# A change to a kernel

A Trainium2 kernel in raw Bass. Each change is traced through the code before it is run; then its result is given, and at the end why.

## The inputs

From the reference program:

~~~python
D_MODEL = 1024
BATCH = 1
SEQ = 256
DEPTH = 1
HG_HEADS = 8
HG_KEY_DIM = 128
HG_VAL_DIM = D_MODEL // HG_HEADS
HG_KEY = HG_HEADS * HG_KEY_DIM
HG_VAL = HG_HEADS * HG_VAL_DIM
HG_CHUNK = 64
SG_GROUPS = 8
SG_GROUP_DIM = 64
SG_WIDTH = SG_GROUPS * SG_GROUP_DIM
SG_CHUNK = 128
FFN_HIDDEN = ((8 * D_MODEL // 3 + 255) // 256) * 256
PLE_DIM = 256
EPS = 1e-6
IN_SPLITS = (HG_KEY, HG_KEY, HG_KEY, HG_VAL, HG_VAL, SG_WIDTH, SG_WIDTH, D_MODEL, D_MODEL)
N_IN = HG_KEY * 3 + HG_VAL * 2 + SG_WIDTH * 2 + D_MODEL * 2
DEPTH_2 = 2
N_MIXERS = 2
FOURIER_GROUPS = 4
FOURIER_GROUP_DIM = D_MODEL // FOURIER_GROUPS
RET_HEADS = 4
RET_QK_DIM = D_MODEL // RET_HEADS
RET_V_DIM = 2 * RET_QK_DIM
RET_CHUNK = 128
ROPE_BASE = 10000.0
D_FF = -(-8 * D_MODEL // (3 * 256)) * 256
_drawn_inputs = setup_inputs
def setup_inputs(seed=0):
    out = dict(first_inputs(seed))
    for name, value in second_inputs(seed + 1).items():
        if name != "x":
            out[name + "_2"] = value
    return out
def setup_inputs(seed=0):
    import zlib
    import numpy as np
    out = dict(_drawn_inputs(seed))
    spreads = {}
    factors = {'sg_b': 2.684,
     'sg_ln_b': 5.742,
     'b_ada_2': 6.359,
     'norm_mix_g_2': 8.0,
     'norm_ffn_g_2': 8.0,
     'final_norm_g_2': 2.824,
     'b_ada_final_2': 4.281}
    for name, (base, spread) in spreads.items():
        noise = np.random.default_rng([zlib.crc32(name.encode()), seed]).standard_normal(out[name].shape)
        drawn = base * np.exp(spread * noise) if base else spread * noise
        out[name] = __import__('jax').numpy.asarray(drawn.astype(out[name].dtype))
    for name, factor in factors.items():
        out[name] = (out[name] * factor).astype(out[name].dtype)
    return out
~~~

## The kernel

This version passes the check below. Parts that the changes do not touch are left out, as marked.

~~~python
from contextlib import ExitStack
import concourse.bass as bass
from concourse import mybir
F32 = mybir.dt.float32
F32R = mybir.dt.float32r
U8 = mybir.dt.uint8
ALU = mybir.AluOpType
ACT = mybir.ActivationFunctionType
AX = mybir.AxisListType
P = 128
S = 256
TT = S // P
D = 1024
KT = D // P
FF = 2816
HALF = 130
# ... lines 17 to 19 left out
RH = 4
RV = 512
EPS = 1e-6
TINY = 1.1754943508222875e-38
WARM = 18
RAW = 3
WS = 4
# ... lines 27 to 33 stand in the diff
NW = 0
for _name, _n in STAGES:
    W0[_name] = NW
    NW += _n
FIRST = 2
ADA_FIRST = 1
BANKS = 3
# ... lines 41 to 44 left out
ADA_TICKS += ffn_adas("ffn0") + [W0["down0"] + j for j in (1, 3, 5)]
ADA_TICKS += ffn_adas("ffn1") + [W0["down1"] + j for j in (1, 3)]
ADA_TICKS += [W0["rva"] + 1, W0["rva"] + 3, W0["rq"] + 1, W0["rq"] + 3, W0["rk"], W0["rvb"], W0["rvb"] + 2]
ADA_TICKS += [W0["rg"] + 5, W0["rg"] + 7] + [W0["ro"] + j for j in range(3)]
# ... lines 49 to 54 left out
def stream_order():
    order = [("w", w) for w in range(WS)]
    for w in range(NW):
        if w + WS < NW:
            order.append(("w", w + WS))
# ... lines 60 to 63 left out
AT_RAW = {c: n for n, c in enumerate(ORDER)}
# ... lines 65 to 67 left out
for _name, _n in [("mix_pre", 8), ("ffn_pre", 8), ("mix_g", 16), ("ffn_g", 16), ("fin_g", 8),
                  ("c", 8), ("gamma", 16), ("sg_b", 8), ("b_ada", 112)]:
    COLS[_name] = NCOL
    NCOL += _n
def plan_psum():
# ... lines 73 to 79 stand in the diff
        u += n
    jobs, release, split, counts, splits, k = {}, [], {}, {}, 0, 0
# ... lines 82 to 88 stand in the diff
             ("norm3", 4, "norm"), ("h1", GROUPS, "split"), ("rows1", 2, "row_copied"),
             ("norm4", 4, "norm"), ("sc", 4, "sc_read"), ("rows2", 2, "row_copied"),
             ("av", 8, "av_read"), ("ty", 8, "split"), ("norm5", 4, "norm"),
             ("h2", GROUPS, "split"), ("rows3", 2, "row_copied"), ("norm6", 4, "fin_read")]
    for name, n, kind in table:
        jobs[name] = k
        for _ in range(n):
            if kind in ("norm", "split"):
                split[k] = splits
                splits += 1
            half = (k - jobs[name]) % 2
            sem = {"norm": ("norm_read", "norm_act")[half], "fin_read": ("fin_read", "fin_act")[half],
                   "split": "lo_done"}.get(kind, kind)
            if kind == "split":
# ... lines 103 to 105 left out
                release.append((sem, counts[sem]))
            k += 1
    return use, jobs, release, split
USE, JOB, RELEASE, SPLIT = plan_psum()
# ... lines 110 to 116 stand in the diff
    return n + 1 + (PIECES - 1) * min(n + 1, FINE)
RQ = {}
NRQ = 0
for _name, _n in [("norm0", 2), ("ln", 2), ("pva", 2), ("pvb", 2), ("mix", 4), ("ffn", 2),
                  ("norm2", 2), ("norm3", 2), ("norm4", 2), ("av", 8), ("norm5", 2), ("norm6", 2)]:
    RQ[_name] = NRQ
    NRQ += _n
SS = {q: n + 1 for n, q in enumerate(RQ[name] + t for name, k in [
    ("norm0", 2), ("mix", 4), ("ffn", 2), ("norm2", 2), ("norm3", 2), ("norm4", 2), ("norm5", 2), ("norm6", 2)]
    for t in range(k))}
def program(nc, stream, x, pT, cols, rows, sg_wT, masks, ident, dft, rot, decay, outT):
    with ExitStack() as ctx:
        base = (nc.sbuf_base + 255) // 256 * 256
        def sb(name, kb, shape, dt=F32):
            return nc.alloc_sbuf_tensor_at(name, shape, dt, offset=int(base + kb * 1024))
# ... lines 132 to 134 left out
        ht = [sb("ht_hi", 96, [P, KT, S], F32R), sb("ht_lo", 104, [P, KT, S], F32R)]
        gt = [sb("gt_hi", 112, [P, FT, S], F32R), sb("gt_lo", 134, [P, FT, S], F32R)]
        xres = sb("xres", 156, [P, TT, D])
        xn = sb("xn", 164, [P, TT, D])
        idn = sb("idn", 172, [P, P])
        ones_r = sb("ones", 172.5, [P, P], F32R)
        ones = ones_r[:].bitcast(F32)
        col = sb("col", 173, [P, NCOL])
        mod = sb("mod", 173.875, [P, 112])
        moda = sb("moda", 174.375, [P, 5, 8])
        lbt = sb("lbt", 174.75, [P, 5, 16])
        expo = sb("expo", 175.125, [P, 4])
        st = sb("st", 175.25, [P, NRQ, 3, 4])
# ... lines 148 to 174 left out
        prow = sb("prow", 185.25, [P, 2, D])
        praw = sb("praw", 193.25, [P, 2, S])
        pt = [sb("pt_hi", 195.25, [P, 2, S], F32R), sb("pt_lo", 197.25, [P, 2, S], F32R)]
# ... lines 178 to 183 left out
        grow = [sb("grow0", 201.25, [P, D]), sb("grow1", 197.25, [P, D])]
# ... lines 185 to 188 left out
        ar = sb("ar", 144, [P, RH, 2, S])
        yr = [sb("yr0", 164, [P, RH * RV]), sb("yr1", 88, [P, RH * RV])]
        gg = sb("gg", 185.25, [P, TT, RH * RV])
        dt = sb("dt", 88, [P, RH, 2, S])
# ... lines 193 to 198 stand in the diff
        warm = ctx.enter_context(nc.psum_tensor("warm", [P, 512], F32))
        sems = {}
        def sem(name):
            if name not in sems:
                sems[name] = ctx.enter_context(nc.semaphore(name))
            return sems[name]
# ... lines 205 to 209 left out
        w_used = sem("w_used")
        half_ready = sem("half_ready")
        evac = [sem("evac0"), sem("evac1")]
        tp_done = sem("tp_done")
# ... lines 214 to 220 left out
        rstd_done = sem("rstd_done")
        xn_done = sem("xn_done")
        x_ready = sem("x_ready")
# ... lines 224 to 227 left out
        x_again = [sem("x_again0"), sem("x_again1")]
        prow_in = sem("prow_in")
        p_in = sem("p_in")
# ... lines 231 to 252 left out
        pt_hi = sem("pt_hi")
        pt_done = sem("pt_done")
# ... lines 255 to 263 left out
        def colv(name, i, n=1):
            return col[:, COLS[name] + i:COLS[name] + i + n]
# ... lines 266 to 270 left out
        def wait_evac(eng, use):
            eng.wait_ge(evac[use % 2], use // 2 + 1)
# ... lines 273 to 276 left out
        def _(sp):
            sp.dma_start(xres[:, 0, :], x[:, 0, :]).then_inc(x_in[0], 16)
            sp.dma_start(idn[:], ident).then_inc(small_in, 16)
            sp.dma_start(xres[:, 1, :], x[:, 1, :]).then_inc(x_in[1], 16)
# ... lines 281 to 338 left out
        def _(pe):
# ... lines 340 to 342 left out
            def wait_chunk(w):
                pe.wait_ge(raw_done, pieces_done(AT_RAW["w", w]))
# ... lines 345 to 347 left out
            def claim(k):
                if k >= BANKS:
                    name, value = RELEASE[k - BANKS]
                    pe.wait_ge(sem(name), value)
# ... lines 352 to 393 left out
            def outer(w, n, use, src, k0=0, before={}, between={}, after={}):
                m = max(0, n - 4)
                order = [(c, t) for c in range(m) for t in range(TT)] + [(c, t) for t in range(TT) for c in range(m, n)]
                for c, t in order:
                    if (c, t) in before:
                        before[c, t]()
                    if t == 0:
                        wait_chunk(w + c)
                    if c == 0:
                        claim_pair(use + t)
                    for half in range(2):
                        if half and (c, t) in between:
                            between[c, t]()
                        for k in range(2):
                            for m, (a, b) in enumerate([(1, 0), (0, 0), (0, 1)]):
                                mm = pe.matmul(pair[(use + t) % 2][:, half, :], src(a, k0 + 2 * c + k, t),
                                               wsp[b][:, (w + c) % WS, k * D + half * 512:k * D + half * 512 + 512],
                                               start=(c == 0 and k == 0 and m == 0),
                                               stop=(c == n - 1 and k == 1 and m == 2))
                    if t == TT - 1:
                        mm.then_inc(w_used, 1)
                    elif c == n - 1:
                        mm.then_inc(half_ready, 1)
                    if (c, t) in after:
                        after[c, t]()
            def outer_by_halves(w, n, use, src, before, after, tail):
                def part(c, t, half):
                    for k in range(2):
                        for m, (a, b) in enumerate([(1, 0), (0, 0), (0, 1)]):
                            mm = pe.matmul(pair[(use + t) % 2][:, half, :], src(a, 2 * c + k, t),
# ... lines 424 to 426 left out
                for c in range(n - 4):
                    for t in range(TT):
# ... lines 429 to 435 left out
                        mm = part(c, t, 1)
                        if t:
                            mm.then_inc(w_used, 1)
                        if (c, t) in after:
                            after[c, t]()
                for c in range(n - 4, n):
# ... lines 442 to 445 left out
                    mm = part(c, 0, 1)
                mm.then_inc(half_ready, 1)
                for c in range(n - 4, n):
                    mm = part(c, 1, 0)
                mm.then_inc(last_half, 1)
                for c in range(n - 4, n):
                    part(c, 1, 1).then_inc(w_used, 1)
                    if c == n - 3:
                        tail()
            def tiles(a):
                return lambda part, k, t: a[part][:, k, t * P:(t + 1) * P]
            def turn(k, srcs):
                claim(k)
                for n, a in enumerate(srcs):
                    mm = pe.transpose(tp[k % BANKS][:, n * P:(n + 1) * P], a, idn[:])
                mm.then_inc(tp_done, 1)
            def turn_tile(name, src, t, ready, n):
                def go():
                    pe.wait_ge(ready, n)
                    for half in range(2):
                        turn(tile_job(name, t) + half,
                             [src[:, t, (4 * half + k) * P:(4 * half + k + 1) * P] for k in range(4)])
                return go
            def wait_split(name, n):
                pe.wait_ge(lo_done, SPLIT[JOB[name]] + n)
            def gate_rows(name, n_done, dg=dg):
                pe.wait_ge(dg_done, n_done)
                for half in range(2):
                    k = JOB[name] + half
                    claim(k)
                    for part in range(2):
                        mm = pe.matmul(tp[k % BANKS][:], ones_r[:],
                                       dg[part][:, 4 * half:4 * half + 4, :].rearrange("p a b -> p (a b)"),
                                       start=(part == 0), stop=(part == 1))
                    mm.then_inc(tp_done, 1)
# ... lines 481 to 483 left out
            def ffn(name, jobs, norm, split):
                turned_head(W0[name], USE[name], norm, split)
# ... lines 486 to 489 left out
            def down(name, jobs, after, tail=None):
                before = {(0, 0): lambda: wait_split(jobs, GROUPS - 2),
                          (GROUPS - 2, 0): lambda: wait_split(jobs, GROUPS - 1),
                          (GROUPS - 1, 0): lambda: wait_split(jobs, GROUPS)}
                after = {(0, 1): lambda: hidden(name.replace("down", "ffn"), jobs, GROUPS - 1), **after}
                if tail is None:
# ... lines 496 to 501 stand in the diff
                    wide_chunk(W0[name] + lv, USE[name] + lv // 2, lv % 2)
                    pe.wait_ge(hg_staged, 8 * half + lv + 1)
                    if lv == 0:
                        pe.wait_ge(hg_sk0, half + 1)
                    for s in range(2):
                        k = job + 2 * lv + s
                        claim(k)
                        for hd in range(HH):
                            mm = pe.matmul(tp[k % BANKS][:, hd * P:(hd + 1) * P], sk[:, hd, s * P:(s + 1) * P],
                                           sq[:, hd, s * P:(s + 1) * P], start=True, stop=True)
                        mm.then_inc(tp_done, 1)
            def across(half):
# ... lines 514 to 516 left out
                for s in range(2):
# ... lines 518 to 520 left out
                    for hd in range(HH):
                        mm = pe.matmul(tp[k % BANKS][:, hd * P:(hd + 1) * P], ks[:, hd, s * P:(s + 1) * P],
                                       qs[:, hd, (1 - s) * P:(2 - s) * P], start=True, stop=True)
                    mm.then_inc(tp_done, 1)
            def values(half):
                pe.wait_ge(sem("p_copied"), 16 * half + 16)
                pe.wait_ge(sem("off_copied"), 2 * half + 2)
                for t in range(TT):
                    k = JOB["pva" if half == 0 else "pvb"] + t
                    claim(k)
                    for hd in range(HH):
                        for s in range(2):
                            mm = pe.matmul(tp[k % BANKS][:, hd * P:(hd + 1) * P], at[:, s, hd, t * P:(t + 1) * P],
                                           vv[:, s, (HH * half + hd) * P:(HH * half + hd + 1) * P],
                                           start=(s == 0), stop=(s == 1))
                    mm.then_inc(tp_done, 1)
# ... lines 537 to 542 left out
            def first_part(c, t, after={}):
                n = SPLIT[tile_job("norm0", t, c)] + 1
                for k in range(4):
# ... lines 546 to 558 left out
                    mm = pe.matmul(out, ht[1][:, ki, tk], w_hi[:, c, wk], start=False, stop=(c == 1 and k == 3))
                    if k in after:
                        after[k]()
                if t == TT - 1:
                    mm.then_inc(w_used, 1)
# ... lines 564 to 577 left out
            for name in ("qa", "fa", "ba"):
                for c in range(2):
                    feat(W0[name] + c, USE[name], c)
                    if name == "ba" and c == 0:
                        pe.wait_ge(ln_done, 2)
                        pe.wait_ge(sgu_in, 48)
                        for t in range(TT):
                            k = JOB["sgu"] + t
                            claim(k)
                            for gr in range(8):
                                mm = pe.matmul(tp[k % BANKS][:, gr * 64:(gr + 1) * 64], sgw[:, gr, :],
                                               vg[:, t, gr * 64:(gr + 1) * 64], start=True, stop=True)
                            mm.then_inc(tp_done, 1)
# ... lines 591 to 605 left out
            outer(W0["wb"], 2, USE["wb"], lambda part, k, t: bt[part][:, t, k * P:(k + 1) * P],
                  after={(0, 0): lambda: across(1), (1, 0): lambda: values(1),
                         (0, 1): turn_tile("ta", zg, 0, a_out, 3)})
            outer(W0["wa"], 4, USE["wa"], tiles(gt),
                  before={(0, 0): lambda: wait_split("ta", 2), (0, 1): lambda: wait_split("ta", 4)},
                  after={(1, 0): turn_tile("ta", zg, 1, a_out, 4),
                         (0, 1): turn_tile("tm", ga, 0, merged, 1)})
            outer(W0["wout"], 4, USE["wout"], tiles(ht),
# ... lines 614 to 628 stand in the diff
                for gr in range(4):
                    k = JOB[name] + gr
                    claim(k)
                    for d in range(2):
                        for n, (a, b) in enumerate(passes(ht, cs)):
                            mm = pe.matmul(tp[k % BANKS][:, 0:2 * HALF].rearrange("p (a b) -> p a b", a=2),
# ... lines 635 to 637 left out
                    mm.then_inc(tp_done, 1)
            def tokens(name, t, groups):
                for gr in groups:
                    wait_split(name, gr + 1)
                    for m in range(2):
                        for part in range(2):
                            for o, (a, b) in enumerate(passes(tt, cs)):
                                mm = pe.matmul(mixed(gr)[:, m * S:(m + 1) * S],
# ... lines 646 to 649 left out
                    if t:
                        mm.then_inc(mix_done, 1)
            features("dft1", 0)
            wait_evac(pe, USE["pleg"])
            wait_evac(pe, USE["pleg"] + 1)
            tokens("dft1", 0, (0, 1))
            turn_tile("norm2", xn, 1, xn_done, 6)()
            tokens("dft1", 0, (2, 3))
            gate_rows("rows0", 1)
            wait_split("norm2b", 2)
            features("dft1b", 1)
            tokens("dft1b", 1, range(4))
            outer(W0["fo"], 4, USE["fo"], tiles(ht),
                  before={(c, 0): lambda c=c: pe.wait_ge(mix_lo, max(c + 1, 2)) for c in range(4)},
                  after={(1, 1): turn_tile("norm3", xn, 0, xn_done, 7)})
            ffn("ffn1", "h1", turn_tile("norm3", xn, 1, xn_done, 8), "norm3")
            down("down1", "h1", after={(4, 1): lambda: gate_rows("rows1", 2),
                                       (GROUPS - 3, 1): turn_tile("norm4", xn, 0, xn_done, 9)})
# ... lines 668 to 671 left out
            for c in range(4):
# ... lines 673 to 675 left out
                if c:
                    for hd in ((), (0,), (1, 2), (3,))[c]:
                        k = JOB["sc"] + hd
                        claim(k)
                        for s in range(2):
                            for d in range(2):
                                mm = pe.matmul(tp[k % BANKS][:, s * S:(s + 1) * S], kr[:, hd, d, s * P:(s + 1) * P],
                                               qr[:, hd, d, :], start=(d == 0), stop=(d == 1))
                        mm.then_inc(tp_done, 1)
# ... lines 685 to 689 left out
            for c in range(8):
# ... lines 691 to 695 left out
                if c < RH:
                    for t in range(TT):
                        k = JOB["av"] + 2 * c + t
                        claim(k)
                        for s in range(2):
                            mm = pe.matmul(tp[k % BANKS][:], ar[:, c, s, t * P:(t + 1) * P], vr[:, s, c * RV:(c + 1) * RV],
                                           start=(s == 0), stop=(s == 1))
                        mm.then_inc(tp_done, 1)
                elif c > RH:
                    turn_head(c - RH - 1)
            outer(W0["ro"], 8, USE["ro"], tiles(gt),
                  before={(0, 0): lambda: wait_split("ty", 2), (2, 0): lambda: wait_split("ty", 4),
                          (4, 0): lambda: wait_split("ty", 6), (6, 0): lambda: wait_split("ty", 8)},
                  after={(0, 1): lambda: turn_head(RH - 1), (5, 1): turn_tile("norm5", xn, 0, xn_done, 11)})
# ... lines 710 to 718 left out
        def _(act):
# ... lines 720 to 728 left out
            def tick(w):
                split_hi(w + WS)
            def pair_ready(w):
                at_least(act, w_used, w + 1)
# ... lines 733 to 741 left out
            def norm_squares(q, t, n_x):
                act.wait_ge(x_ready, n_x) if n_x else act.wait_ge(x_in[t], 16)
                sc.activation(xn[:, t, :], xres[:, t, :], ACT.Square, accum_out=st[:, q, 0, 0:1]).then_inc(ss_done, 1)
# ... lines 745 to 759 left out
            def norm_his(name, t, scale, shift=None):
                norm_hi(name, t, 0)
                norm_scaled(name, t, scale, shift, hb[:, (tile_job(name, t) + 1) % 2, :])
                norm_hi(name, t, 1)
            def post_squares(q, t, w, use, halves):
                if t == 0:
                    act.wait_ge(half_ready, halves)
                else:
                    pair_ready(w)
                sc.activation(xn[:, t, :].rearrange("p (a b) -> p a b", a=2), pair[(use + t) % 2][:], ACT.Square,
                              accum_out=st[:, q, 0, 0:1]).then_inc(ss_done, 1)
            def turned(k, dst, q, t):
                hi(k, dst[0][:, 4 * q:4 * q + 4, t * P:(t + 1) * P], _four(tp[k % BANKS][:], k))
            def turned_tile(name, dst, t):
                for q in range(2):
                    turned(JOB[name] + 2 * t + q, dst, q, t)
# ... lines 776 to 854 left out
            sc.activation(lbt[:, 1, :], lbt[:, 0, :], ACT.Exp).then_inc(lb_e, 1)
# ... lines 856 to 863 left out
            def head_gates(half):
                q, f, b = ("qa", "fa", "ba") if half == 0 else ("qb", "fb", "bb")
                tick(W0[q])
                if half:
                    act.wait_ge(tp_done, JOB["offa"] + 2)
# ... lines 869 to 871 left out
                sc.activation(qf[:], pair[USE[q] % 2][:].rearrange(as4, b=2), ACT.Silu).then_inc(evac[USE[q] % 2], 1)
                if half == 0:
                    act.wait_ge(crow_in, 16)
                    sc.activation(crow[:], crow[:], ACT.Silu).then_inc(ca_done, 1)
# ... lines 876 to 882 left out
                sc.activation(kf[:], pair[USE[f] % 2][:].rearrange(as4, b=2), ACT.Sigmoid, scale=-1.0).then_inc(evac[USE[f] % 2], 1)
# ... lines 884 to 890 left out
                sc.activation(kb[:], pair[USE[b] % 2][:].rearrange(as4, b=2), ACT.Sigmoid, scale=-1.0).then_inc(evac[USE[b] % 2], 1)
                tick(W0[b] + 1)
            def boundary(w, q, name, n_x, scale, shift):
                norm_squares(q, 0, n_x)
                tick(w - 3)
                tick(w - 2)
                norm_his(name, 0, scale, shift)
                tick(w - 1)
                norm_squares(q + 1, 1, n_x + 1)
                tick(w)
                norm_his(name, 1, scale, shift)
# ... lines 902 to 921 left out
            turned_tile("ta", gt, 0)
            tick(W0["wb"] + 1)
            turned_tile("ta", gt, 1)
            tick(W0["wa"])
            turned_tile("tm", ht, 0)
            tick(W0["wa"] + 1)
            tick(W0["wa"] + 2)
# ... lines 929 to 967 stand in the diff
            def dft_his(name, t, groups):
                for gr in groups:
                    k = JOB[name] + gr
                    act.wait_ge(tp_done, k + 1)
# ... lines 972 to 978 stand in the diff
                              ACT.Sigmoid).then_inc(evac[(USE["pleg"] + t) % 2], 1)
                if t:
                    dft_his("dft1", 0, (0, 1))
                norm_squares(RQ["norm2"] + t, t, 5 + t)
# ... lines 983 to 985 left out
                norm_his("norm2", t, moda[:, 0, :], mod[:, 0:8])
            gate_rows("rows0", grow[0])
# ... lines 988 to 990 left out
            def mix_his(groups):
                for gr in groups:
                    act.wait_ge(mix_done, gr + 1)
                    sc.activation(ht[0][:, 2 * gr:2 * gr + 2, :], mixed(gr).rearrange("p (a b) -> p a b", a=2),
                                  ACT.Copy).then_inc(mix_hi, 1)
# ... lines 996 to 1049 left out
            for half in range(2):
                act.wait_ge(x_ready, 14 + half)
                part = slice(half * 512, (half + 1) * 512)
                sc.activation(xn[:, 1, part], xres[:, 1, part], ACT.Square,
                              accum_out=st[:, RQ["norm6"] + 1, 0, half:half + 1]).then_inc(ss_done, 1)
            norm_scaled("norm6", 1, moda[:, 4, :], mod[:, 96:104], outb[:, 3, :])
        @block.vector
        def _(dve):
            v = nc.vector
            steps = [0]
            def link(ins):
                steps[0] += 1
                ins.then_inc(step, 1)
                dve.wait_ge(step, steps[0])
            def as_f32(a):
                return a.bitcast(F32)
# ... lines 1066 to 1074 left out
            def ada(a):
                n = AT_RAW["a", a]
                wait_landed(dve, n)
                for half in range(2):
                    src = raw[:, n % RAW, half * D:(half + 1) * D]
                    ins = v.scalar_tensor_tensor(out=src, in0=src, scalar=1.0, in1=crow[:], op0=ALU.mult, op1=ALU.mult,
                                                 accum_out=mod[:, 2 * a + half:2 * a + half + 1])
                ins.then_inc(raw_done, 1)
            def tick(w):
                split_lo(w + WS)
                if w in ADA_STATIC:
                    ada(ADA_STATIC[w])
# ... lines 1087 to 1091 left out
            def mean(q):
                dve.wait_ge(ss_done, SS[q])
                v.tensor_scalar(st[:, q, 1, 0:1], st[:, q, 0, 0:1], 1.0 / D, EPS, ALU.mult, ALU.add).then_inc(ms_done, 1)
# ... lines 1095 to 1099 left out
            def norm(q, t, before=None):
                if before is not None:
                    tick(before)
                mean_square(q)
                v.tensor_scalar(xn[:, t, :], xres[:, t, :], st[:, q, 2, 0:1], None, ALU.mult).then_inc(xn_done, 1)
# ... lines 1105 to 1121 left out
            def norm_jobs(name, t, scale, shift=None, between=None):
                k = tile_job(name, t)
                scaled(name, t, scale, shift, hb[:, k % 2, :])
                dve.wait_ge(norm_read, RELEASE[k][1])
                norm_lo(name, t, 0)
                if between is not None:
                    tick(between)
                norm_lo(name, t, 1)
# ... lines 1130 to 1135 left out
            def turned_tile(name, dst, hi32, t):
                for q in range(2):
                    turned(JOB[name] + 2 * t + q, dst, hi32, q, t)
            def post(q, t, use, row):
                mean_square(q)
                p = (use + t) % 2
                v.scalar_tensor_tensor(out=two(xn[:, t, :]), in0=pair[p][:], scalar=st[:, q, 2, 0:1], in1=two(row),
                                       op0=ALU.mult, op1=ALU.mult).then_inc(evac[p], 1)
                wait_evac(dve, use + t)
                v.tensor_tensor(xres[:, t, :], xres[:, t, :], xn[:, t, :], ALU.add).then_inc(x_ready, 1)
            def gated_post(t, use, w, halves, row, rows):
                ready(use, t, w, halves)
                dve.wait_ge(sem("row_copied"), rows)
                p = (use + t) % 2
                v.tensor_tensor(two(xn[:, t, :]), pair[p][:], two(row), ALU.mult).then_inc(evac[p], 1)
                wait_evac(dve, use + t)
                v.tensor_tensor(xres[:, t, :], xres[:, t, :], xn[:, t, :], ALU.add).then_inc(x_ready, 1)
# ... lines 1153 to 1158 left out
            def gate_diagonals(at_col, read=None, dg=dg):
# ... lines 1160 to 1164 left out
                for part in range(2):
                    ins = v.tensor_tensor(dg[part][:], idn[:].unsqueeze(1).to_broadcast([P, KT, P]),
# ... lines 1167 to 1310 left out
            for t in range(TT):
# ... lines 1312 to 1314 left out
                v.tensor_scalar(st[:, q, 1, 0:1], mv[:, t, 1:2], EPS, None, ALU.add).then_inc(ms_done, 1)
                dve.wait_ge(rstd_done, q + 1)
# ... lines 1317 to 1321 left out
            def gate_positions():
                for t in range(TT):
                    k = JOB["sgu"] + t
                    dve.wait_ge(tp_done, k + 1)
                    v.tensor_tensor(vg[:, t, :].rearrange("p (a b) -> p a b", a=8), tp[k % BANKS][:].rearrange("p (a b) -> p a b", a=8),
                                    colv("sg_b", 0, 8).unsqueeze(2).to_broadcast([P, 8, 64]), ALU.add).then_inc(sem("sgu_read"), 1)
# ... lines 1328 to 1364 left out
            def gated_b(t):
                ready(USE["wb"], t, W0["wb"] + 1, 1)
                wait_evac(dve, USE["gb"] + 1)
                v.tensor_tensor(two(gb[:, t, :]), two(gb[:, t, :]), pair[(USE["wb"] + t) % 2][:],
                                ALU.mult).then_inc(evac[(USE["wb"] + t) % 2], 1)
            def merge(t):
                ready(USE["wa"], t, W0["wa"] + 3, 2)
                p = (USE["wa"] + t) % 2
                v.tensor_tensor(two(ga[:, t, :]), two(ga[:, t, :]), pair[p][:], ALU.mult).then_inc(evac[p], 1)
# ... lines 1374 to 1379 left out
            turned_tile("ta", gt, gt32, 0)
# ... lines 1381 to 1384 left out
            turned_tile("ta", gt, gt32, 1)
            merge(0)
            turned_tile("tm", ht, ht32, 0)
            tick(W0["wa"])
            tick(W0["wa"] + 1)
            tick(W0["wa"] + 2)
            merge(1)
            tick(W0["wa"] + 3)
            turned_tile("tm", ht, ht32, 1)
# ... lines 1394 to 1406 stand in the diff
                tick(w + c)
                if c == 0:
                    hidden_los("h0", GROUPS - 1)
# ... lines 1410 to 1425 stand in the diff
            w = W0["pleg"] + 3
            def dft_los(name, t, groups):
                for gr in groups:
                    k = JOB[name] + gr
# ... lines 1430 to 1436 stand in the diff
                if t:
                    dft_los("dft1", 0, (1,))
                norm(RQ["norm2"] + t, t)
                if t:
                    dft_los("dft1", 0, (2, 3))
                norm_jobs("norm2", t, moda[:, 0, :], mod[:, 0:8])
# ... lines 1443 to 1446 left out
            def mix_los(groups):
                for gr in groups:
                    dve.wait_ge(mix_hi, gr + 1)
                    v.tensor_tensor(ht[1][:, 2 * gr:2 * gr + 2, :], mixed(gr).rearrange("p (a b) -> p a b", a=2),
                                    ht32[:, 2 * gr:2 * gr + 2, :], ALU.subtract).then_inc(mix_lo, 1)
# ... lines 1452 to 1456 left out
            mod_scale(1, 32, colv("ffn_g", 0, 8))
            def boundary(w, use, halves, row, rows, q, name, scale, shift, columns=None):
                if columns is not None:
                    columns()
                gated_post(0, use, w, halves, row, rows)
                norm(q, 0)
                norm_jobs(name, 0, scale, shift, between=w - 3)
                tick(w - 2)
                gated_post(1, use, w, halves, row, rows)
# ... lines 1466 to 1472 stand in the diff
                if w == W0["down1"]:
                    hidden_los("h1", GROUPS - 1)
                    mod_columns(40, 48, 24)
# ... lines 1476 to 1482 stand in the diff
            for n, name in enumerate(("rq", "rk")):
                dst = qr if n == 0 else kr
                for m in range(2):
                    tick(W0[name] + 2 * m)
                    use = USE[name] + m
                    dve.wait_ge(w_used, W0[name] + 2 * m + 2)
                    src = pair[use % 2][:].rearrange("p a (x s) -> p (a x) s", x=2)
# ... lines 1490 to 1492 left out
                    v.tensor_tensor(rab[:, 1, :, :], src, rt[:, 1:2, :].to_broadcast([P, 4, S]), ALU.mult).then_inc(evac[use % 2], 1)
                    wait_evac(dve, use)
                    c, d = [rab[:, y, :, :].rearrange("p (a x) s -> p a x s", x=2) for y in range(2)]
                    v.tensor_tensor(dst[:, 2 * m:2 * m + 2, 0, :], c[:, :, 0, :], d[:, :, 1, :], ALU.subtract)
# ... lines 1497 to 1501 left out
            for c in range(4):
                for hd in ((), (0,), (1, 2), (3,))[c]:
                    k = JOB["sc"] + hd
                    dve.wait_ge(tp_done, k + 1)
# ... lines 1506 to 1508 left out
            def gated_head(hd):
                dve.wait_ge(sem("av_read"), 2 * hd + 2)
                wait_evac(dve, USE["rg"] + hd)
                for t in range(TT):
                    z = gg[:, t, hd * RV:(hd + 1) * RV]
                    ins = v.tensor_tensor(z, z, yr[t][:, hd * RV:(hd + 1) * RV], ALU.mult)
# ... lines 1515 to 1519 left out
            for c in range(5):
                tick(W0["rg"] + c)
                if c < RH:
                    for t in range(TT):
                        k, q = JOB["av"] + 2 * c + t, RQ["av"] + 2 * c + t
                        dve.wait_ge(tp_done, k + 1)
                        link(v.bn_stats(bn[:, t, :], tp[k % BANKS][:]))
                        link(v.bn_aggr(mv[:, t, :], bn[:, t, :]))
                        v.tensor_scalar(st[:, q, 1, 0:1], mv[:, t, 1:2], EPS, None, ALU.add).then_inc(ms_done, 1)
                    for t in range(TT):
                        k, q = JOB["av"] + 2 * c + t, RQ["av"] + 2 * c + t
                        dve.wait_ge(rstd_done, q + 1)
                        v.tensor_scalar(yr[t][:, c * RV:(c + 1) * RV], tp[k % BANKS][:], mv[:, t, 0:1], st[:, q, 2, 0:1],
                                        ALU.subtract, ALU.mult).then_inc(sem("av_read"), 1)
# ... lines 1534 to 1542 left out
            tick(W0["rg"] + 7)
            tick(W0["ro"])
            head_los(3)
            for w in range(W0["ro"] + 1, W0["ro"] + 4):
                tick(w)
# ... lines 1548 to 1554 stand in the diff
            hidden_los("h2", GROUPS - 1)
            mod_columns(88, 96, 48)
            gate_diagonals(88)
            for w in range(W0["down2"] + 1, W0["down2"] + GROUPS - 1):
# ... lines 1559 to 1565 stand in the diff
            for half in range(2):
                dve.wait_ge(w_used, W0["down2"] + GROUPS) if half else dve.wait_ge(last_half, 1)
                part = slice(half * 512, (half + 1) * 512)
                link(v.tensor_tensor(xn[:, 1, part], pair[use % 2][:, half, :], grow[1][:, part], ALU.mult))
                v.tensor_tensor(xres[:, 1, part], xres[:, 1, part], xn[:, 1, part], ALU.add).then_inc(x_ready, 1)
                dve.wait_ge(ss_done, SS[q] + half)
                if half == 0:
                    link(v.tensor_scalar(st[:, q, 1, 1:2], st[:, q, 0, 0:1], 1.0 / D, EPS, ALU.mult, ALU.add))
                else:
                    v.scalar_tensor_tensor(out=st[:, q, 1, 0:1], in0=st[:, q, 0, 1:2], scalar=1.0 / D, in1=st[:, q, 1, 1:2],
                                           op0=ALU.mult, op1=ALU.add).then_inc(ms_done, 1)
            dve.wait_ge(rstd_done, q + 1)
            for half in range(2):
                part = slice(half * 512, (half + 1) * 512)
                v.tensor_scalar(xn[:, 1, part], xres[:, 1, part], st[:, q, 2, 0:1], None,
                                ALU.mult).then_inc(xn_done if half else xn_half, 1)
            scaled("norm6", 1, moda[:, 4, :], mod[:, 96:104], outb[:, 2, :])
def kernel(**inputs):
# ... lines 1584 to 1600 left out
    def outer(w):
        return w.reshape(-1, 2, P, D).transpose(0, 2, 1, 3).reshape(-1, P, 2048)
# ... lines 1603 to 1609 left out
    ri, fi, fo = get("w_ret_in_2")[0], get("w_ffn_in_2"), get("w_ffn_out_2")
# ... lines 1611 to 1621 left out
    for half, h in enumerate("ab"):
# ... lines 1623 to 1671 left out
~~~

## The check

Each version is built for the chip and then run in the instruction-level simulator with its race detector on. The run must end, and the outputs must be finite and agree with the reference within bounds. A version can fail by a data race, a semaphore race, a deadlock, NaN or inf, wrong values, a read of memory that it has not written, or a refusal by the build. The simulator fills memory that was never written with NaN and refuses most reads of bytes that still belong to an earlier tile.

## Change 1, to the kernel above

~~~diff
--- before.py
+++ after.py
@@ -27,7 +27,7 @@
 GROUPS = FT // 2
 STAGES = [("zu", 2), ("zv", 2), ("qa", 2), ("fa", 2), ("ba", 2), ("zi", 4), ("zg", 4),
           ("qb", 2), ("fb", 2), ("bb", 2), ("ga", 4), ("gb", 4), ("wb", 2), ("wa", 4),
-          ("wout", 4), ("ffn0", 2 * GROUPS), ("down0", GROUPS), ("ple", 1), ("pleg", 4),
+          ("wout", 4), ("ple", 1), ("ffn0", 2 * GROUPS), ("down0", GROUPS), ("pleg", 4),
           ("fo", 4), ("ffn1", 2 * GROUPS), ("down1", GROUPS), ("rva", 4), ("rq", 4), ("rk", 4), ("rvb", 4),
           ("rg", 8), ("ro", 8), ("ffn2", 2 * GROUPS), ("down2", GROUPS)]
 W0 = {}
@@ -73,7 +73,7 @@
     use, u = {}, 0
     for name, n in [("zu", 1), ("zv", 1), ("qa", 1), ("fa", 1), ("ba", 1), ("zi", 2), ("zg", 2),
                     ("qb", 1), ("fb", 1), ("bb", 1), ("ga", 2), ("gb", 2), ("wb", 2), ("wa", 2),
-                    ("wout", 2), ("ffn0", GROUPS), ("down0", 2), ("ple", 2), ("pleg", 2),
+                    ("wout", 2), ("ffn0", GROUPS), ("down0", 2), ("pleg", 2),
                     ("fo", 2), ("ffn1", GROUPS), ("down1", 2), ("rva", 2), ("rq", 2), ("rk", 2), ("rvb", 2),
                     ("rg", 4), ("ro", 2), ("ffn2", GROUPS), ("down2", 2)]:
         use[name] = u
@@ -82,7 +82,7 @@
     table = [("norm0", 4, "norm"), ("sgu", 2, "sgu_read"), ("pa", 16, "p_copied"),
              ("offa", 2, "off_copied"), ("pva", 2, "pv_read"), ("tb", 2, "split"), ("pb", 16, "p_copied"),
              ("offb", 2, "off_copied"), ("pvb", 2, "pv_read"), ("ta", 4, "split"),
-             ("tm", 4, "split"), ("norm1", 4, "norm"),
+             ("tm", 4, "split"), ("norm1", 2, "norm"), ("ple", 4, "ple_read"), ("norm1b", 2, "norm"),
              ("h0", GROUPS, "split"), ("tx", 4, "split"),
              ("norm2", 2, "norm"), ("dft1", 4, "split"),
              ("norm2b", 2, "norm"), ("rows0", 2, "row_copied"), ("dft1b", 4, "split"),
@@ -110,7 +110,7 @@
 def tile_job(name, t, half=0):
     if name == "norm0":
         return JOB[name] + 2 * half + t
-    return (JOB["norm2b"] if name == "norm2" and t else JOB[name] + 2 * t) + half
+    return (JOB[name + "b"] if name in ("norm1", "norm2") and t else JOB[name] + 2 * t) + half
 PIECES = 4
 FINE = 2
 def pieces_done(n):
@@ -193,6 +193,7 @@
         rt = sb("rt", 205.25, [P, 2, S])
         rab = sb("rab", 164, [P, 2, 4, S])
         gsig = sb("gsig", 118, [P, TT, D])
+        plex = sb("plex", 199.25, [P, TT, D])
         outb = sb("outb", 185.25, [P, 4, 512])
         pair = [ctx.enter_context(nc.psum_tensor(f"pair{i}", [P, 2, 512], F32)) for i in range(2)]
         tp = [ctx.enter_context(nc.psum_tensor(f"tp{i}", [P, 512], F32)) for i in range(BANKS)]
@@ -496,6 +497,19 @@
                     outer(W0[name], GROUPS, USE[name], tiles(gt), before=before, after=after)
                 else:
                     outer_by_halves(W0[name], GROUPS, USE[name], tiles(gt), before, after, tail)
+            def embed():
+                pe.wait_ge(pt_done, 1)
+                w = W0["ple"]
+                wait_chunk(w)
+                for n in range(4):
+                    t, half = n // 2, n % 2
+                    claim(JOB["ple"] + n)
+                    for k in range(2):
+                        for m, (a, b) in enumerate([(1, 0), (0, 0), (0, 1)]):
+                            mm = pe.matmul(tp[(JOB["ple"] + n) % BANKS][:], pt[a][:, k, t * P:(t + 1) * P],
+                                           wsp[b][:, w % WS, k * D + half * 512:k * D + half * 512 + 512],
+                                           start=(k == 0 and m == 0), stop=(k == 1 and m == 2))
+                    mm.then_inc(tp_done, 1)
             def levels(half, name):
                 job = JOB["pa" if half == 0 else "pb"]
                 for lv in range(8):
@@ -614,15 +628,13 @@
                   before={(0, 0): lambda: wait_split("tm", 2), (0, 1): lambda: wait_split("tm", 4)},
                   after={(1, 0): turn_tile("tm", ga, 1, merged, 2),
                          (2, 1): turn_tile("norm1", xn, 0, xn_done, 3)})
+            embed()
             ffn("ffn0", "h0", turn_tile("norm1", xn, 1, xn_done, 4), "norm1")
-            down("down0", "h0", after={})
-            pe.wait_ge(pt_done, 1)
-            outer(W0["ple"], 1, USE["ple"], tiles(pt),
-                  after={(0, 0): turn_tile("tx", xres, 0, x_ready, 3)})
+            down("down0", "h0", after={(GROUPS - 2, 1): turn_tile("tx", xres, 0, x_ready, 3)})
             outer(W0["pleg"], 4, USE["pleg"], tiles(ht),
                   before={(0, 0): lambda: wait_split("tx", 2), (0, 1): lambda: wait_split("tx", 4)},
                   between={(2, 1): turn_tile("norm2", xn, 0, xn_done, 5)},
-                  after={(1, 0): turn_tile("tx", xres, 1, x_ready, 4)})
+                  after={(2, 0): turn_tile("tx", xres, 1, x_ready, 4)})
             wait_split("norm2", 2)
             pe.wait_ge(cs_done, 1)
             def features(name, t):
@@ -929,39 +941,42 @@
             tick(W0["wa"] + 3)
             turned_tile("tm", ht, 1)
             w = W0["wout"]
-            for t in range(TT):
-                post_squares(RQ["mix"] + 2 * t, t, w + 3, USE["wout"], 3)
-                tick(w + 2 if t else w)
-                norm_squares(RQ["mix"] + 2 * t + 1, t, 1 + t)
-                tick(w + 3 if t else w + 1)
-                norm_his("norm1", t, colv("ffn_pre", 0, 8))
+            def embedded(n):
+                k = JOB["ple"] + n
+                act.wait_ge(tp_done, k + 1)
+                sc.activation(plex[:, n // 2, n % 2 * 512:(n % 2 + 1) * 512], tp[k % BANKS][:],
+                              ACT.Copy).then_inc(sem("ple_read"), 1)
+            post_squares(RQ["mix"], 0, w + 3, USE["wout"], 3)
+            tick(w)
+            norm_squares(RQ["mix"] + 1, 0, 1)
+            act.wait_ge(p_in, 16)
+            sc.activation(pt[0][:], praw[:], ACT.Copy).then_inc(pt_hi, 1)
+            tick(w + 1)
+            norm_his("norm1", 0, colv("ffn_pre", 0, 8))
+            post_squares(RQ["mix"] + 2, 1, w + 3, USE["wout"], 3)
+            tick(w + 2)
+            embedded(0)
+            tick(w + 3)
+            norm_squares(RQ["mix"] + 3, 1, 2)
+            for n in range(1, 4):
+                embedded(n)
+            tick(W0["ple"])
+            norm_his("norm1", 1, colv("ffn_pre", 0, 8))
             ffn("ffn0", "h0")
             w = W0["down0"]
             for c in range(GROUPS - 4):
                 tick(w + c)
                 if c == 0:
                     hidden_his("h0", GROUPS - 1)
-                    act.wait_ge(p_in, 16)
-                    sc.activation(pt[0][:], praw[:], ACT.Copy).then_inc(pt_hi, 1)
             post_squares(RQ["ffn"], 0, w + GROUPS - 1, USE["down0"], 4)
             tick(w + GROUPS - 4)
             tick(w + GROUPS - 3)
+            turned_tile("tx", ht, 0)
             tick(w + GROUPS - 2)
             post_squares(RQ["ffn"] + 1, 1, w + GROUPS - 1, USE["down0"], 4)
             tick(w + GROUPS - 1)
-            for t in range(TT):
-                if t == 0:
-                    act.wait_ge(half_ready, 5)
-                else:
-                    pair_ready(W0["ple"])
-                act.wait_ge(x_ready, 3 + t)
-                sc.activation(xn[:, t, :].rearrange("p (a b) -> p a b", a=2), pair[(USE["ple"] + t) % 2][:],
-                              ACT.Copy).then_inc(evac[(USE["ple"] + t) % 2], 1)
-                if t:
-                    tick(W0["ple"])
-                turned_tile("tx", ht, t)
+            turned_tile("tx", ht, 1)
             act.wait_ge(dft_in, 16)
-            act.wait_ge(w_used, W0["ple"] + 1)
             act.wait_ge(x_ready, 4)
             sc.activation(cs[0][:], csr[:], ACT.Copy).then_inc(cs_hi, 1)
             w = W0["pleg"] + 3
@@ -972,7 +987,7 @@
                     hi(k, tt[0][:, t, gr, :], tp[k % BANKS][:, 0:2 * HALF])
             for t in range(TT):
                 if t == 0:
-                    act.wait_ge(half_ready, 6)
+                    act.wait_ge(half_ready, 5)
                 else:
                     pair_ready(w)
                 sc.activation(gsig[:, t, :].rearrange("p (a b) -> p a b", a=2), pair[(USE["pleg"] + t) % 2][:],
@@ -1394,13 +1409,25 @@
             ada(ADA_AT[LATE_ADA])
             dve.wait_ge(prow_in, 16)
             w = W0["wout"]
-            for t in range(TT):
-                dve.wait_ge(x_again[t], 16)
-                post(RQ["mix"] + 2 * t, t, USE["wout"], prow[:, 0, :])
-                norm(RQ["mix"] + 2 * t + 1, t, w + 2 if t else w)
-                if t:
-                    tick(w + 3)
-                norm_jobs("norm1", t, colv("ffn_pre", 0, 8), between=None if t else w + 1)
+            def scale_norm(q, t):
+                dve.wait_ge(rstd_done, q + 1)
+                v.tensor_scalar(xn[:, t, :], xres[:, t, :], st[:, q, 2, 0:1], None, ALU.mult).then_inc(xn_done, 1)
+            dve.wait_ge(x_again[0], 16)
+            post(RQ["mix"], 0, USE["wout"], prow[:, 0, :])
+            mean(RQ["mix"] + 1)
+            dve.wait_ge(pt_hi, 1)
+            v.tensor_tensor(pt[1][:], praw[:], as_f32(pt[0][:]), ALU.subtract).then_inc(pt_done, 1)
+            scale_norm(RQ["mix"] + 1, 0)
+            tick(w)
+            norm_jobs("norm1", 0, colv("ffn_pre", 0, 8), between=w + 1)
+            dve.wait_ge(x_again[1], 16)
+            post(RQ["mix"] + 2, 1, USE["wout"], prow[:, 0, :])
+            tick(w + 2)
+            mean(RQ["mix"] + 3)
+            tick(w + 3)
+            scale_norm(RQ["mix"] + 3, 1)
+            tick(W0["ple"])
+            norm_jobs("norm1", 1, colv("ffn_pre", 0, 8))
             ffn("ffn0", "h0")
             w = W0["down0"]
             for c in range(GROUPS - 4):
@@ -1410,16 +1437,13 @@
                     mod_columns(0, 24, 12)
                     mod_scale(0, 8, colv("mix_g", 0, 8))
                     gate_diagonals(16)
-                    dve.wait_ge(pt_hi, 1)
-                    v.tensor_tensor(pt[1][:], praw[:], as_f32(pt[0][:]), ALU.subtract).then_inc(pt_done, 1)
             post(RQ["ffn"], 0, USE["down0"], prow[:, 1, :])
             tick(w + GROUPS - 4)
             tick(w + GROUPS - 3)
-            post(RQ["ffn"] + 1, 1, USE["down0"], prow[:, 1, :])
             turned_tile("tx", ht, ht32, 0)
             tick(w + GROUPS - 2)
+            post(RQ["ffn"] + 1, 1, USE["down0"], prow[:, 1, :])
             tick(w + GROUPS - 1)
-            tick(W0["ple"])
             turned_tile("tx", ht, ht32, 1)
             dve.wait_ge(cs_hi, 1)
             v.tensor_tensor(cs[1][:], csr[:], as_f32(cs[0][:]), ALU.subtract).then_inc(cs_done, 1)
@@ -1430,7 +1454,8 @@
                     lo(k, tt[1][:, t, gr, :], tt32[:, t, gr, :], tp[k % BANKS][:, 0:2 * HALF])
             for t in range(TT):
                 wait_evac(dve, USE["pleg"] + t)
-                link(v.tensor_tensor(xn[:, t, :], xn[:, t, :], gsig[:, t, :], ALU.mult))
+                dve.wait_ge(sem("ple_read"), 2 * t + 2)
+                link(v.tensor_tensor(xn[:, t, :], plex[:, t, :], gsig[:, t, :], ALU.mult))
                 if t:
                     dft_los("dft1", 0, (0,))
                 v.tensor_tensor(xres[:, t, :], xres[:, t, :], xn[:, t, :], ALU.add).then_inc(x_ready, 1)
@@ -1466,7 +1491,7 @@
                 norm(q + 1, 1, w - 1)
                 tick(w)
                 norm_jobs(name, 1, scale, shift)
-            boundary(W0["fo"] + 3, USE["fo"], 7, grow[0][:], 2, RQ["norm3"], "norm3", moda[:, 1, :], mod[:, 24:32])
+            boundary(W0["fo"] + 3, USE["fo"], 6, grow[0][:], 2, RQ["norm3"], "norm3", moda[:, 1, :], mod[:, 24:32])
             ffn("ffn1", "h1")
             for w in range(W0["down1"], W0["down1"] + GROUPS - 4):
                 tick(w)
@@ -1476,7 +1501,7 @@
                     gate_diagonals(40, JOB["rows0"] + 2)
             mod_columns(48, 64, 32)
             mod_scale(2, 56, colv("mix_g", 8, 8))
-            boundary(W0["down1"] + GROUPS - 1, USE["down1"], 8, grow[1][:], 4, RQ["norm4"], "norm4", moda[:, 2, :], mod[:, 48:56])
+            boundary(W0["down1"] + GROUPS - 1, USE["down1"], 7, grow[1][:], 4, RQ["norm4"], "norm4", moda[:, 2, :], mod[:, 48:56])
             for c in range(4):
                 tick(W0["rva"] + c)
             dve.wait_ge(rot_in, 16)
@@ -1548,7 +1573,7 @@
             def last_columns():
                 mod_columns(72, 88, 44)
                 mod_scale(3, 80, colv("ffn_g", 8, 8))
-            boundary(W0["ro"] + 7, USE["ro"], 9, grow[0][:], 6, RQ["norm5"], "norm5", moda[:, 3, :], mod[:, 72:80],
+            boundary(W0["ro"] + 7, USE["ro"], 8, grow[0][:], 6, RQ["norm5"], "norm5", moda[:, 3, :], mod[:, 72:80],
                      last_columns)
             ffn("ffn2", "h2")
             tick(W0["down2"])
@@ -1559,7 +1584,7 @@
                 tick(w)
             mod_columns(96, 112, NADA)
             mod_scale(4, 104, colv("fin_g", 0, 8))
-            gated_post(0, USE["down2"], W0["down2"] + GROUPS - 1, 10, grow[1][:], 8)
+            gated_post(0, USE["down2"], W0["down2"] + GROUPS - 1, 9, grow[1][:], 8)
             norm(RQ["norm6"], 0)
             scaled("norm6", 0, moda[:, 4, :], mod[:, 96:104], outb[:, 0, :])
             q, use = RQ["norm6"] + 1, USE["down2"] + 1
~~~

### Trace

1. Inventory, hunk by hunk.
 - STAGES: chunk `ple` moves before `ffn0`, so W0 of `ffn0` and `down0` rises by 1.
 - USE: `ple` (2 uses) goes, so later uses fall by 2.
 - Jobs: `norm1` 4 becomes `norm1` 2, `ple` 4 (`ple_read`), `norm1b` 2; `tile_job` follows.
 - SBUF: `plex` at 199.25, 8 KiB.
 - PE: `embed()` uses the `tp` banks and `pt`; the old `outer(W0["ple"], 1, ...)` goes; the `tx` turns move to `(GROUPS - 2, 1)` of `down0` and `(2, 0)` of `pleg`.
 - ACT: `pt_hi`, `embedded(n)`, new tick order, `half_ready` 6 to 5, the wait on `w_used` for `ple` dropped.
 - DVE: `pt_done` moves up, the norms are split into `mean` and `scale_norm`, `plex` is read in the `pleg` loop, half counts 7, 8, 9, 10 become 6, 7, 8, 9.

2. Does moving the chunk break its place in the stream? W0 and AT_RAW are computed from STAGES. The host packing is left out. `for half, h in enumerate("ab")` builds both halves although `zi` and `zg` lie between `ba` and `qb` in STAGES, which suggests packing by name. The printed lines give nothing against it.

3. Pair uses. The removed block made one increment on each of `evac[0]` and `evac[1]`. Two uses fewer keeps the parity, and `wait_evac` asks `use // 2 + 1`, one less on each side. These counts balance.

4. `half_ready`. The old `outer` for `ple` had n=1 and raised it once, at t=0. `down0` still sees 4, then `pleg` 5, `fo` 6, `down1` 7, `ro` 8, `down2` 9. All printed waits carry these numbers.

5. Jobs. PE claims `norm1` tile 0 in `wout`, then 4 `ple` jobs, then `norm1b`, which is the table order. `norm1` to `norm1b` is 6 jobs, so `hb[:, k % 2, :]` keeps its parity. `ple` takes no split number, so the four `norm1` splits stay consecutive. Each `ple` job has 6 matmuls of 512 fp32 columns into one bank, with start on the first only. One bank is 2 KiB, as the Trainium skill's PSUM page gives it, so the output fits.

6. `plex` covers 199.25 to 207.25, over `grow1` (197.25 to 201.25), `grow0` (201.25 to 205.25) and `rt` (205.25 to 207.25). ACT fills `grow0` in `gate_rows("rows0", grow[0])`, after `norm_squares(RQ["norm2"] + t, t, 5 + t)` has waited for x_ready 6. DVE makes that increment after its last read of `plex`. When `rt` is loaded, and who held these bytes before, is left out.

7. Can `pt` be ready for `embed`? ACT waits `p_in`, writes `pt[0]` and raises `pt_hi`; DVE raises `pt_done`; PE waits for it. The old wait `act.wait_ge(w_used, W0["ple"] + 1)` before writing `cs[0]` guarded the PE's reads of `pt` if they share bytes. `embedded(3)` now waits for the last `ple` job's `tp_done`, earlier on the same ACT stream, so those reads are complete.

8. What did the removed `outer` signal besides `half_ready`? Its line is `if t == TT - 1: mm.then_inc(w_used, 1)`, one increment for chunk `ple`. In `embed()` the only increment is `mm.then_inc(tp_done, 1)`, four times. Does another changed line raise `w_used`? None in the diff does, and the unprinted PE lines are untouched.

9. Is `w_used` a count of chunks that must include `ple`? `pair_ready(w)` is `at_least(act, w_used, w + 1)`. The rotary code waits `w_used` at `W0[name] + 2 * m + 2`. The end waits at `W0["down2"] + GROUPS`, which is NW. The passing version reaches NW with one increment per chunk. NW is unchanged, while the increments are now NW - 1, so the last wait cannot be met.

10. An earlier certain stop, from printed lines. FF=2816 gives GROUPS=11. Let B be W0["down0"]. After `down0`'s final chunk, `w_used` is B + 10 instead of B + 11.
 - ACT runs `post_squares(RQ["ffn"] + 1, 1, w + GROUPS - 1, ...)`, which waits for B + 11.
 - The next PE increment is in `outer(W0["pleg"], 4, ...)`. With n=4, m is 0, so the order is (0,0), (1,0), (2,0), (3,0), (0,1). The first `w_used` increment is at (0,1).
 - Before that, `after={(2, 0): turn_tile("tx", xres, 1, x_ready, 4)}` makes PE wait for x_ready 4.
 - x_ready 4 comes from DVE's `post(RQ["ffn"] + 1, 1, ...)`, whose `mean_square` depends on the `ss_done` of the very `post_squares` that ACT has not started.
 ACT waits for PE, PE for DVE, and DVE for ACT.

11. Does it stop still earlier? `tick(W0["ple"])` stands before `norm_his("norm1", 1, ...)` and `norm_jobs("norm1", 1, ...)` and refills the slot of chunk `ple`. If `split_hi` and `split_lo` wait for `w_used` at `ple` + 1, only `ffn0`'s first chunk can supply it. That chunk's second tile needs the `norm1` tile 1 splits, which come after the tick on both engines. The bodies of the splits and of `turned_head` are left out, so this stop is likely, while step 10 is proved by the printed code.

12. Does the moved `tx` tile 0 turn add a cycle of its own? It waits for x_ready 3, which needs half_ready 4 from (10,0) of `down0`, issued before (9,1). DVE then runs the ticks for B + 7 and B + 8, whose uses at (7,1) and (8,1) also precede it. With correct counts this place would run through.

13. Weighing. The unseen tenants of `plex` might give a race. The missing increment of `w_used` is certain on every schedule and closes a cycle among PE, ACT and DVE no later than the end of `down0`, probably at the tick after `embed`. The forecast is a hang.

Verdict before the run: it deadlocks (chance of passing: 3 in 100).

### Result

The version deadlocked.

~~~text
DeadlockException: Deadlock detected!
simulate(): machine quiescent with 45 timeline(s) still parked — deadlock:
  core 0 I-244: parked on SemWait { wait: SyncWait { sync_type: semaphore, id: 108, ant_name: Some("raw_done"), wait_mode: sem_ge_imm, wait_value: Some(60), wait_reg: None }, receive_overhead_ns: 0 }
  core 0 I-2556: parked on SemWait { wait: SyncWait { sync_type: semaphore, id: 108, ant_name: Some("raw_done"), wait_mode: sem_ge_imm, wait_value: Some(60), wait_reg: None }, receive_overhead_ns: 29 }
~~~

## Trying a fix

Steps 8 and 9 found it: `embed()` never raises `w_used`. Both printed waits, `raw_done` (id 108) at 60, ask by `pieces_done` for stream item 53, likely chunk `W0["ple"] + 4`, whose refill step 11 suspected. The repair supplies that increment after all `ple` reads.

~~~diff
--- before.py
+++ after.py
@@ -511,4 +511,6 @@
                                            start=(k == 0 and m == 0), stop=(k == 1 and m == 2))
                     mm.then_inc(tp_done, 1)
+                pe.matmul(warm[:, 0:P], pt[0][:, 0, 0:P], wsp[0][:, w % WS, 0:P],
+                          start=True, stop=True).then_inc(w_used, 1)
             def levels(half, name):
                 job = JOB["pa" if half == 0 else "pb"]
~~~

The last product already carries `tp_done`, so a small matmul into the `warm` bank follows it and carries `w_used`. Matmuls complete in order, so its increment covers every read of chunk `ple`, and the total becomes NW again. New risks are an unseen use of `warm`, the unseen tenants of `plex` and `pt`, and the load of `rt`. The count is certain; the tenants keep real doubt. Chance of passing: 70 in 100.

The patched version passed the check.

The run confirms that the missing `w_used` increment was the fault and that the rest of the change passes with it. It is a cure; the patched version was not run on a chip. It costs one extra matmul whose product is unused, gives up no part of the change, and the printed code shows no second place to mend. That both waits go by `pieces_done`, and that item 53 is chunk `W0["ple"] + 4`, stays a guess at left-out lines.

## Why change 1 failed

The rule comes from the code: `w_used` counts one release per weight chunk, and every later wait is an absolute count. Before the change `outer` kept it for chunk `ple` with `if t == TT - 1: mm.then_inc(w_used, 1)`. The Trainium skill's TensorE page says that matmuls complete in program order, so an increment on a matmul after the four jobs covers their weight reads. A chip would hang as well (not run).

The trace in hindsight. The forecast was right, and steps 8 and 9 decided it. Step 10's cycle holds for the printed lines, but the run stopped sooner: `raw_done` stayed below 60, and chunk 65, the first of `down0`, asks for at least 72. The place was most likely the tick of step 11, which rested on the left-out bodies of `split_hi`, `split_lo` and `turned_head`. The message names `raw_done`, not `w_used`, so it fits that place without proving it. The patched version settles the open doubts in the simulator: the packing of step 2 and the bytes of `plex` in step 6 gave no failure, and the `evac` and `half_ready` counts of steps 3 and 4 hold.

To carry over. When a matmul block that consumes a streamed weight chunk is replaced by a hand-written one, list every semaphore the old block raised and check that the slot-release count still rises once per chunk, after the last read of that chunk.
